# A change to a kernel

A Trainium2 kernel in raw Bass. Each change is traced through the code before it is run; then its result is given, and at the end why.

## The inputs

From the reference program:

~~~python
D_MODEL = 1024
BATCH = 1
SEQ = 256
DEPTH = 2
DEC_BATCH = 1
DEC_SEQ = 512
PAST_LEN = 128
GRID_W = 64
HEAD_DIM = 64
AXIAL_DIM = HEAD_DIM // 2
GQA_HEADS = 8
GQA_KV_HEADS = 2
GQA_GROUP = GQA_HEADS // GQA_KV_HEADS
DIFF_HEADS = 4
DIFF_V_DIM = 2 * HEAD_DIM
GQA_Q = GQA_HEADS * HEAD_DIM
GQA_KV = GQA_KV_HEADS * HEAD_DIM
DIFF_QK = DIFF_HEADS * 2 * HEAD_DIM
DIFF_V = DIFF_HEADS * DIFF_V_DIM
MIX_WIDTH = GQA_Q + DIFF_V
IN_WIDTH = GQA_Q + 2 * GQA_KV + 2 * DIFF_QK + DIFF_V
SPLITS = (GQA_Q, GQA_Q + GQA_KV, GQA_Q + 2 * GQA_KV, GQA_Q + 2 * GQA_KV + DIFF_QK, GQA_Q + 2 * GQA_KV + 2 * DIFF_QK)
D_FF = ((8 * D_MODEL + 3 * 256 - 1) // (3 * 256)) * 256
ROPE_THETA = 10000.0
Q_BLOCK = 128
NORM_EPS = 1e-6
DIFF_NORM_EPS = 1e-5
kernel_name = "hybrid_gqa_axial_diffattn_encoder"
_drawn_inputs = setup_inputs
def setup_inputs(seed: int = 0) -> dict:
    key = jax.random.key(seed)
    ks = jax.random.split(key, 18)
    f32 = jnp.float32
    def gain(k, shape):
        return 1.0 + 0.02 * jax.random.normal(k, shape, f32)
    return {
        "x_prompt": jax.random.normal(ks[0], (BATCH, SEQ, D_MODEL), f32),
        "x_sample": jax.random.normal(ks[1], (DEC_BATCH, DEC_SEQ, D_MODEL), f32),
        "w_in": jax.random.normal(ks[2], (DEPTH, D_MODEL, IN_WIDTH), f32) * D_MODEL ** -0.5,
        "w_out": jax.random.normal(ks[3], (DEPTH, MIX_WIDTH, D_MODEL), f32) * MIX_WIDTH ** -0.5,
        "attn_norm": gain(ks[4], (DEPTH, D_MODEL)),
        "gqa_q_norm": gain(ks[5], (DEPTH, HEAD_DIM)),
        "gqa_k_norm": gain(ks[6], (DEPTH, HEAD_DIM)),
        "diff_lambda_q1": 0.1 * jax.random.normal(ks[7], (DEPTH, HEAD_DIM), f32),
        "diff_lambda_k1": 0.1 * jax.random.normal(ks[8], (DEPTH, HEAD_DIM), f32),
        "diff_lambda_q2": 0.1 * jax.random.normal(ks[9], (DEPTH, HEAD_DIM), f32),
        "diff_lambda_k2": 0.1 * jax.random.normal(ks[10], (DEPTH, HEAD_DIM), f32),
        "diff_sub_norm": gain(ks[11], (DEPTH, DIFF_V_DIM)),
        "ffn_norm": gain(ks[12], (DEPTH, D_MODEL)),
        "w_gate_up": jax.random.normal(ks[13], (DEPTH, D_MODEL, 2 * D_FF), f32) * D_MODEL ** -0.5,
        "w_down": jax.random.normal(ks[14], (DEPTH, D_FF, D_MODEL), f32) * D_FF ** -0.5,
        "final_norm": gain(ks[15], (D_MODEL,)),
    }
def setup_inputs(seed=0):
    import zlib
    import numpy as np
    out = dict(_drawn_inputs(seed))
    spreads = {}
    factors = {'gqa_q_norm': 8.0,
     'gqa_k_norm': 8.0,
     'diff_lambda_q2': 4.136,
     'diff_sub_norm': 3.656,
     'ffn_norm': 3.2,
     'final_norm': 2.842}
    for name, (base, spread) in spreads.items():
        noise = np.random.default_rng([zlib.crc32(name.encode()), seed]).standard_normal(out[name].shape)
        drawn = base * np.exp(spread * noise) if base else spread * noise
        out[name] = __import__('jax').numpy.asarray(drawn.astype(out[name].dtype))
    for name, factor in factors.items():
        out[name] = (out[name] * factor).astype(out[name].dtype)
    return out
~~~

## The kernel

This version passes the check below. Parts that the changes do not touch are left out, as marked.

~~~python
import concourse.bass as bass
from concourse import mybir
from contextlib import ExitStack
F32 = mybir.dt.float32
# ... lines 5 to 10 stand in the diff
P = 128
D = 1024
KT = D // P
T_PROMPT, T_SAMPLE = 2, 4
T = T_PROMPT + T_SAMPLE
TOK = T * P
HALF_TOK = TOK // 2
L = 2
HD = 64
DIFF_V = 512
FF = 2816
# ... lines 22 to 24 left out
COLS = 512
PROJ = [(512, 256, 4, 2), (0, 512, 2, 8), (768, 512, 2, 8), (1280, 512, 2, 8), (1792, 512, 2, 0)]
G_KV, G_Q, G_DQ, G_DK, G_DV = range(5)
# ... lines 28 to 33 left out
OUT_R = 4
# ... lines 35 to 41 left out
SPLIT = 2
assert CHUNKS % RAW == 0
GROUPS = [2, 4, 4, 4, 4, 4]
FIRST = [sum(GROUPS[:_g]) for _g in range(len(GROUPS))]
# ... lines 46 to 48 left out
RING = 8
RING_SLOT = [4, 5, 6, 7, 0, 1, 2, 3]
BANK_X, BANK_Y, BANK_Z = (0, 3), (1, 4), (2, 5)
# ... lines 52 to 59 left out
def operand(j, product):
    if j == 0:
        return OUT_R + {1: 0, 2: 1, 5: 4, 6: 5, 7: 7, 4: 9, 3: 10}[product]
    if j == 1 and product in (1, 2, 5, 6):
        return OUT_R + {1: 2, 2: 3, 5: 6, 6: 8}[product]
    if j == FT - 1:
        return stage_start(j) + {1: 0, 2: 2, 5: 3, 6: 4, 7: 6, 4: 8, 3: 9}[product]
    if product in (1, 2, 5, 6):
        return stage_start(j) + {1: 0, 2: 2, 5: 3, 6: 6}[product]
    if j == FT - 2:
        return stage_start(FT - 1) + {7: 1, 4: 5, 3: 7}[product]
    return stage_start(j + 1) + {7: 1, 4: 4, 3: 5}[product]
def group_of(j):
    g = max(i for i, f in enumerate(FIRST) if f <= j)
    return g, j - FIRST[g]
# ... lines 75 to 78 left out
OPERANDS = OUT_R + 7 * FT + 2 * FT
PRODUCT_1 = [operand(_j, 1) for _j in range(FT)]
# ... lines 81 to 103 left out
SOURCE = {}
for _j in range(FT):
    _gs, _us = (0, 1) if _j % 2 else (2, 3)
    SOURCE[operand(_j, 1)] = (_gs, ("gate", _j), 0, None)
    SOURCE[operand(_j, 2)] = (_gs, ("gate", _j), COLS, None)
    SOURCE[operand(_j, 5)] = (_gs, ("gate", _j), 0, combination(_j, 0))
    SOURCE[operand(_j, 6)] = (_gs, ("gate", _j), 0, combination(_j, 2))
    SOURCE[operand(_j, 7)] = (_us, ("up", _j), 0, combination(_j, 1))
    SOURCE[operand(_j, 4)] = (_gs, ("gate", _j), COLS, combination(_j, 3))
    SOURCE[operand(_j, 3)] = (_us, ("up", _j), COLS, None)
# ... lines 114 to 125 left out
BLOCKS = [(A11, 0), (A12, 0), (A11, 1), (A12, 1), (S1, 0), (A22, 0), (S2, 0), (S3, 0), (S4, 0), (A22, 1), (S1, 1),
# ... lines 127 to 129 left out
BLOCK_BANK = [5 + _e % 3 if _e < 15 else 6 + _e % 2 for _e in range(len(BLOCKS))]
BLOCK_BEFORE = [max([_i for _i in range(_e) if BLOCK_BANK[_i] == BLOCK_BANK[_e]], default=None) for _e in range(len(BLOCKS))]
def mixed_at(e):
    p, t = divmod(e, 6)
    if e < GROUPED:
# ... lines 135 to 140 stand in the diff
    return (0, T_PROMPT * P, t) if t < T_PROMPT else (T_PROMPT * P, T_SAMPLE * P, t - T_PROMPT)
def build(nc, x_prompt, x_sample, w_in, w_out, gqa_q_norm, gqa_k_norm, lam_vectors, sub_gains, gains, w_gate_up,
          w_down, ident_c, rope_c, laminit_c, y_prompt, y_sample):
    ctx = ExitStack()
    with ctx:
        def sb(name, shape, dt=F32, where=ctx):
            return where.enter_context(nc.sbuf_tensor(name, shape, dt))
        class Signal:
            def __init__(self, name, per, credit=0):
                self.sem = ctx.enter_context(nc.semaphore(name))
                self.per, self.credit = per, credit
# ... lines 152 to 162 stand in the diff
        probT = stage[:, 4:6, :].bitcast(F16).rearrange("p h (s k q) -> p h s k q", s=2, q=P)
        gain = sb("gain", [P, D])
        ident = sb("ident", [P, P])
# ... lines 166 to 173 stand in the diff
        lam_dif = sb("lam_dif", [P, L])
        lam_s = sb("lam_s", [P, 2, L])
        laminit = sb("laminit", [P, 2, L])
# ... lines 177 to 179 left out
        sub_all = sb("sub_all", [P, L])
# ... lines 181 to 193 left out
        ratio = sb("ratio", [P, T])
        eps_row = sb("eps_row", [P, T])
# ... lines 196 to 207 stand in the diff
            k_lo = sb("k_lo", [P, TOK], F32R, attn)
            mix = sb("mix", [P, T, P], F32, attn)
        lam_in = qkT[:, 0, 0:4 * L * HD].rearrange("p (i l d) -> p i l d", i=4, l=L)
# ... lines 211 to 221 stand in the diff
            actT_lo = sb("actT_lo", [P, GROUP, TOK], F32R, ffn)
        stage_flat = stage[:, :, :].rearrange("p t c -> p (t c)")
        def tile_part(j, i):
            at0 = (j % 2) * 4 * HALF_TOK + i * HALF_TOK
            return stage_flat[:, at0:at0 + HALF_TOK]
        def gate_pair(j):
            at0 = (j % 2) * 4 * HALF_TOK
            return stage_flat[:, at0:at0 + 2 * HALF_TOK]
        def up_pair(j):
            at0 = (j % 2) * 4 * HALF_TOK + 2 * HALF_TOK
            return stage_flat[:, at0:at0 + 2 * HALF_TOK]
        S1_AT = [HALF_TOK, HALF_TOK + COLS, 5 * HALF_TOK]
        def s1_row(p):
            return stage_flat[:, S1_AT[p]:S1_AT[p] + COLS]
        def block_of(b):
            if b < 3:
# ... lines 238 to 244 stand in the diff
            s = RING_SLOT[r % RING]
            if s == 7:
                return ring7_hi[:, :], ring7_lo[:, :]
            if s == 6:
                return ring6_hi[:, :], ring6_lo[:, :]
            if s >= 4:
                return x_hi[s - 4][:, :], x_lo[s - 4][:, :]
            cols = slice(s % 2 * COLS, (s % 2 + 1) * COLS)
            return w_hi[s // 2][:, cols], w_lo[s // 2][:, cols]
# ... lines 254 to 257 left out
        bank = ctx.enter_context(nc.psum_tensor("bank", [P, 8, 512], F32))
# ... lines 259 to 266 left out
        ident_loaded = Signal("ident_loaded", 0)
# ... lines 268 to 273 stand in the diff
        w_used = Signal("w_used", CHUNKS_IN - len(PROJ) + 2)
# ... lines 275 to 277 left out
        x_added = Signal("x_added", (4 + 2 * len(GROUPS)) * T)
# ... lines 279 to 332 left out
        ff_hi = Signal("ff_hi", OPERANDS)
        ff_lo = Signal("ff_lo", OPERANDS)
# ... lines 335 to 343 left out
        silu1_done = Signal("silu1_done", FT)
        silu2_done = Signal("silu2_done", FT)
        act_ready = Signal("act_ready", FT)
# ... lines 347 to 376 left out
        def at(i, n=1):
            return bass.ds(i, n)
        PARTS = (slice(0, T_PROMPT * P), slice(T_PROMPT * P, TOK))
# ... lines 380 to 385 stand in the diff
                x_sample[0, (t - T_PROMPT) * P:(t - T_PROMPT + 1) * P, :]
            engine.dma_start(x[:, t, :], src).then_inc(x_loaded[t].sem, 16)
        def row(ap):
            return ap.partition_broadcast(P)
        @block.sync
        def _(sp):
            load_x(sp, 0)
            sp.dma_start(ident[:, :], ident_c).then_inc(ident_loaded.sem, 16)
            def load(l, n, src, k, cols):
                if n < RAW and l:
                    sp.wait_ge(ff_lo.sem, ff_lo.at(l - 1, operand(FT - 1, 3 if n else 4)))
                elif n >= CHUNKS - RAW:
                    sp.wait_ge(ff_lo.sem, ff_lo.at(l, 2 * (n - CHUNKS + RAW) + 1))
# ... lines 399 to 448 left out
            for t in range(T):
                dst = y_prompt[0, t * P:(t + 1) * P, :] if t < T_PROMPT else \
                    y_sample[0, (t - T_PROMPT) * P:(t - T_PROMPT + 1) * P, :]
                sp.wait_ge(h_ready.sem, h_ready.at(L, t))
# ... lines 453 to 456 left out
        def _(pool):
            def lambda_loads():
                pool.dma_start(lam_in[:, :, :, :].rearrange("p i l d -> p (i l d)"),
                               row(lam_vectors.rearrange("i l d -> (i l d)"))).then_inc(lam_loaded.sem, 16)
                pool.dma_start(laminit[:, :, :], laminit_c).then_inc(laminit_loaded.sem, 16)
            def later_loads():
                for i, src in enumerate((gqa_q_norm, gqa_k_norm)):
                    pool.dma_start(qk_gain[:, i, :, :].rearrange("p l d -> p (l d)"),
                                   row(src.rearrange("l d -> (l d)"))).then_inc(const_loaded.sem, 16)
                pool.dma_start(sub_all[:, :], sub_gains).then_inc(const_loaded.sem, 16)
# ... lines 467 to 472 stand in the diff
                pool.wait_ge(mean_ready.sem, mean_ready.at(l, e))
                pool.tensor_tensor(out, mean, neg_half[:, 0:out.shape[1]], ALU.pow).then_inc(out_ready.sem, 1)
            def row_rms(l, m, t):
                e = T + POS[t] if m else t
                c = slice(t, t + 1)
                inverse_rms(l, e, ss[:, c], ss_done, ms[:, c], ms_done, rstd[:, c], rstd_done, eps_col[:, 0:1])
            def norm(l, m):
                for t in range(T):
                    row_rms(l, m, t)
                    if l == 0 and t == 3:
# ... lines 483 to 488 stand in the diff
                pool.tensor_tensor(r2[:, 0:COLS], r2[:, COLS:D], r1[:, 0:COLS], ALU.subtract).then_inc(s34_done.sem, 1)
            def fourth_row(l, p):
                r1 = h_rows[:, p, :]
                pool.wait_ge(block_tr.sem, block_tr.at(l, EVENT[A12, p]))
                pool.tensor_tensor(r1[:, COLS:D], r1[:, COLS:D], r1[:, 0:COLS],
                                   ALU.subtract).then_inc(s34_done.sem, 1)
            def first_combinations(l, j):
                gs, us = (0, 1) if j % 2 else (2, 3)
                gate, up = raw_of(gs), raw_of(us)
                pool.wait_ge(ff_loaded[us].sem, loaded(l, us, ("up", j)))
                pool.wait_ge(ff_lo.sem, ff_lo.at(l, operand(j, 1)))
                pool.tensor_tensor(gate[:, 0:COLS], up[:, 0:COLS], gate[:, 0:COLS],
                                   ALU.subtract).then_inc(t_done.sem, 1)
                pool.wait_ge(t_done.sem, t_done.at(l, combination(j, 0)))
                pool.tensor_tensor(up[:, 0:COLS], up[:, COLS:2 * COLS], up[:, 0:COLS],
                                   ALU.subtract).then_inc(t_done.sem, 1)
# ... lines 505 to 514 left out
            def split_low(l, p, part, i, b):
                cols = PARTS[part]
                hi, lo = ((q_hi, q_lo), (k_hi, k_lo))[i]
# ... lines 518 to 520 left out
            def split_both(l, p, part, i, b):
                cols = PARTS[part]
                hi = (q_hi, k_hi)[i]
# ... lines 524 to 526 left out
            def chunk_low(l, n):
                pool.wait_ge(w_hi_done.sem, w_hi_done.at(l, n))
                pool.tensor_tensor(w_lo[n % SPLIT][:, :], w_raw[n % RAW][:, :], w_hi[n % SPLIT][:, :].bitcast(F32),
                                   ALU.subtract).then_inc(w_lo_done.sem, 1)
            def split_chunk(l, n):
                pool.wait_ge(w_loaded[n % RAW].sem, (l * (CHUNKS // RAW) + n // RAW + 1) * 16)
                pool.wait_ge(USED[n - SPLIT][0].sem, USED[n - SPLIT][0].at(l, USED[n - SPLIT][1]))
                pool.tensor_copy(w_hi[n % SPLIT][:, :], w_raw[n % RAW][:, :]).then_inc(w_hi_done.sem, 1)
                chunk_low(l, n)
            def head_rms(l, p, t):
# ... lines 537 to 541 left out
                pool.tensor_scalar(mix[:, t, :], mix[:, t, :], orstd[:, c], None, ALU.mult).then_inc(mix_diff.sem, 1)
            pool.wait_ge(pool_consts.sem, 2)
            for l in range(L):
                norm(l, 0)
                if l == 0:
                    later_loads()
# ... lines 548 to 553 stand in the diff
                        e = g * T + t
                        b = t % 2
                        if e >= 2:
# ... lines 557 to 562 stand in the diff
                for p in range(4):
                    for part in range(2):
# ... lines 565 to 589 left out
                third_row(l, 2)
                fourth_row(l, 2)
# ... lines 592 to 597 stand in the diff
            def high(l, n0, turn, used, event):
                act.wait_ge(w_loaded[n0 % RAW].sem, (l * (CHUNKS // RAW) + (turn + 1)) * 16)
                if used is not None:
                    act.wait_ge(used.sem, used.at(l, event))
                act.activation(w_hi[n0 % SPLIT][:, :], w_raw[n0 % RAW][:, :], ACT.Copy).then_inc(w_hi_done.sem, 1)
            def high_at(l, n):
                if n < SPLIT:
# ... lines 605 to 608 left out
            def output_high(l, r):
                n = CHUNKS_IN + 4 + r // 2
                act.wait_ge(w_loaded[n % RAW].sem, (l * (CHUNKS // RAW) + n // RAW + 1) * 16)
                act.activation(ring_of(r)[0], w_raw[n % RAW][:, r % 2 * COLS:(r % 2 + 1) * COLS],
                               ACT.Copy).then_inc(ff_hi.sem, 1)
            def operand_high(l, r):
                s, what, off, made = SOURCE[r]
                act.wait_ge(ff_loaded[s].sem, loaded(l, s, what))
                if made is not None:
                    act.wait_ge(t_done.sem, t_done.at(l, made))
                if r < RING - 1:
                    act.wait_ge(late_used.sem, late_used.at(l, r - OUT_R))
                elif r == RING - 1:
                    act.wait_ge(out_done.sem, out_done.at(l, 2 * T - 2))
                elif r - RING == OUT_R - 1:
# ... lines 624 to 630 stand in the diff
            act.wait_ge(pool_consts.sem, 1)
            act.activation(hms[:, 0, :], neg_half[:, :], ACT.Exp)
# ... lines 633 to 705 left out
            def keep_p1(l, j):
                act.wait_ge(ff_used.sem, ff_used.at(l, USED_AT[operand(j, 1)] - 1))
                if j >= 2:
                    act.wait_ge(actT_lo_done.sem, actT_lo_done.at(l, j - 2))
                act.activation(tile_part(j, 0), bank[:, BANK_X[j % 2], 0:HALF_TOK], ACT.Copy).then_inc(p1_kept.sem, 1)
            def keep_u2(l, j):
                act.wait_ge(ff_used.sem, ff_used.at(l, USED_AT[operand(j, 6)] - 1))
                if j >= 2:
                    act.wait_ge(act_ready.sem, act_ready.at(l, j - 2))
                act.activation(tile_part(j, 2), bank[:, BANK_X[j % 2], 0:HALF_TOK], ACT.Copy).then_inc(u2_kept.sem, 1)
            def keep_u3(l, j):
                act.wait_ge(ff_used.sem, ff_used.at(l, USED_AT[operand(j, 7)] - 1))
# ... lines 718 to 730 stand in the diff
                    g, kk = group_of(j - GROUP)
                    act.wait_ge(ff_used.sem, ff_used.at(l, USED_AT[down_operand(g, 1, kk)] - 1))
                act.wait_ge(act_ready.sem, act_ready.at(l, j))
                act.activation(actT_hi[:, k, :], gate_pair(j), ACT.Copy).then_inc(actT_hi_done.sem, 1)
            def copy_qkT(l, g, t):
# ... lines 736 to 738 left out
                act.activation(qkT[:, b0:b0 + nb, t * P:(t + 1) * P],
                               bank[:, BANK_T + t % 2, 0:nb * P].rearrange("p (k q) -> p k q", q=P), ACT.Copy,
                               scale=HD ** -0.5 if g in (G_Q, G_DQ) else 1.0).then_inc(qkT_done.sem, 1)
# ... lines 742 to 769 left out
            def exp(l, e, t, h):
                S = seq_of(t)[1]
# ... lines 772 to 775 left out
            def split_high(part, dst, b):
                cols = PARTS[part]
# ... lines 778 to 783 left out
            def probT_high(l, e, t, h, b, scale):
                nk = seq_of(t)[1] // P
                act.wait_ge(pT_tr[h].sem, pT_tr[h].at(l, e))
                act.activation(probT[:, b, 0, 0:nk, :],
                               bank[:, BANK_PT + b, 0:nk * P].rearrange("p (k q) -> p k q", q=P), ACT.Copy,
                               scale=scale).then_inc(pT_hi[h].sem, 1)
# ... lines 790 to 797 left out
            def squares(l, p, t):
                act.wait_ge(o_done.sem, o_done.at(l, p * T + t))
                b = t % 2
                act.activation(headsq[:, b * P:(b + 1) * P], bank[:, BANK_O, 0:P], ACT.Square,
                               scale=1 / 8, accum_out=oss[:, t:t + 1]).then_inc(oss_done.sem, 1)
# ... lines 803 to 830 left out
            for l in range(L):
# ... lines 832 to 836 left out
                for g, (_, _, k, _) in enumerate(PROJ):
                    for c in range(KT // k):
# ... lines 839 to 842 left out
                        if g and c == 2:
                            for t in range(T):
# ... lines 845 to 850 stand in the diff
                        if c == KT // k - 1:
# ... lines 852 to 930 left out
        def _(dve):
# ... lines 932 to 947 left out
            def first_combinations(l, j):
# ... lines 949 to 951 left out
                dve.wait_ge(ff_lo.sem, ff_lo.at(l, operand(j, 1)))
                dve.tensor_tensor(gate[:, 0:COLS], up[:, 0:COLS], gate[:, 0:COLS],
                                   ALU.subtract).then_inc(t_done.sem, 1)
                dve.wait_ge(t_done.sem, t_done.at(l, combination(j, 0)))
                dve.tensor_tensor(up[:, 0:COLS], up[:, COLS:2 * COLS], up[:, 0:COLS],
                                   ALU.subtract).then_inc(t_done.sem, 1)
            def second_combinations(l, j):
                gs, us = (0, 1) if j % 2 else (2, 3)
                gate, up = raw_of(gs), raw_of(us)
                dve.wait_ge(ff_lo.sem, ff_lo.at(l, operand(j, 5)))
                if j == 1:
                    dve.wait_ge(t_done.sem, t_done.at(l, combination(0, 3)))
                dve.tensor_tensor(gate[:, 0:COLS], up[:, COLS:2 * COLS], gate[:, 0:COLS],
                                   ALU.subtract).then_inc(t_done.sem, 1)
                dve.wait_ge(t_done.sem, t_done.at(l, combination(j, 2)))
# ... lines 967 to 987 stand in the diff
                dve.wait_ge(h_ready.sem, h_ready.at(l, T + POS[p + 3]))
# ... lines 989 to 991 left out
                dve.tensor_tensor(r1[:, 0:COLS], s1_row(p), r1[:, 0:COLS], ALU.subtract).then_inc(s12_done.sem, 1)
            def gate_first(l, j):
                dve.wait_ge(ff_used.sem, ff_used.at(l, USED_AT[operand(j, 2)] - 1))
                dve.wait_ge(p1_kept.sem, p1_kept.at(l, j))
                dve.tensor_tensor(tile_part(j, 0), tile_part(j, 0), bank[:, BANK_Z[j % 2], 0:HALF_TOK],
                                  ALU.add).then_inc(c11_done.sem, 1)
            def up_second(l, j):
                dve.wait_ge(ff_used.sem, ff_used.at(l, USED_AT[operand(j, 5)] - 1))
                dve.wait_ge(u3_kept.sem, u3_kept.at(l, j))
                dve.tensor_tensor(tile_part(j, 3), tile_part(j, 3), bank[:, BANK_Y[j % 2], 0:HALF_TOK],
                                  ALU.add).then_inc(c22_done.sem, 1)
            def up_first(l, j):
                dve.wait_ge(ff_used.sem, ff_used.at(l, USED_AT[operand(j, 3)] - 1))
                dve.wait_ge(u2_kept.sem, u2_kept.at(l, j))
                dve.tensor_tensor(tile_part(j, 2), tile_part(j, 2), bank[:, BANK_Y[j % 2], 0:HALF_TOK],
                                  ALU.add).then_inc(c12_done.sem, 1)
            def gated(l, j):
# ... lines 1009 to 1015 stand in the diff
                dve.tensor_tensor(actT_lo[:, k, :], gate_pair(j), actT_hi[:, k, :].bitcast(F32),
                                  ALU.subtract).then_inc(actT_lo_done.sem, 1)
            def transposed_low(l, t):
                for b in range(2):
                    e = 2 * t + b
                    dve.wait_ge(hT_hi_done.sem, hT_hi_done.at(l, e))
                    dst = (slice(None), slice(4 * b, 4 * b + 4), slice(t * P, (t + 1) * P))
                    dve.tensor_tensor(hT_lo[dst], bank[:, BANK_T + b, :].rearrange("p (k q) -> p k q", q=P),
                                      hT_hi[dst].bitcast(F32), ALU.subtract).then_inc(hT_lo_done.sem, 1)
            def add_down(l, g, c, t):
                o = down_order(c).index(t)
                dve.wait_ge(ff_used.sem, ff_used.at(l, USED_AT[down_operand(g, c, GROUPS[g] - 1)] - T + o))
# ... lines 1028 to 1038 left out
            def value_rest(l, g, t):
                e = t if g == G_KV else T + t
                cols, src, rest = value_place(g, t)
# ... lines 1042 to 1045 left out
            def third_part(l, g, t):
                e = t if g == G_KV else T + t
                cols, _, rest = value_place(g, t)
# ... lines 1049 to 1079 left out
            def rotate(l, g, t):
# ... lines 1081 to 1085 left out
                if g < 2:
# ... lines 1087 to 1089 left out
                    groups, half = 2, HD // 4
                else:
                    dve.wait_ge(copied.sem, copied.at(l, e - 2 * T))
                    cos, sin = rope[:, 0, pos, :], rope[:, 1, pos, :]
                    groups, half = 1, HD // 2
# ... lines 1095 to 1112 left out
            def row_max(l, e, t):
                S = seq_of(t)[1]
# ... lines 1115 to 1125 left out
            def combine(l, p, t):
                S = seq_of(t)[1]
# ... lines 1128 to 1138 left out
            def mixT_low(l, p, part, gqa, e=0):
                t0, n = (0, 2) if part == 0 else (2, 4)
                dve.wait_ge(mixT_hi_done.sem, mixT_hi_done.at(l, p * 2 + part))
                cols = slice(t0 * P, (t0 + n) * P)
                dst, hi = one(hT_lo[:, at(p), cols]), one(hT_hi[:, at(p), cols]).bitcast(F32)
# ... lines 1144 to 1237 left out
            for l in range(L):
# ... lines 1239 to 1249 left out
                for g, (_, _, k, _) in enumerate(PROJ):
                    for c in range(KT // k):
# ... lines 1252 to 1254 left out
                            continue
# ... lines 1256 to 1261 stand in the diff
                            low(l, n + 2, n + 2)
# ... lines 1263 to 1339 left out
                for j in range(2, FT - 1):
# ... lines 1341 to 1354 left out
                    if g is not None:
# ... lines 1356 to 1361 stand in the diff
                s = stage_start(FT - 1)
# ... lines 1363 to 1402 left out
        def _(pe):
# ... lines 1404 to 1443 left out
            def rows_product(l, t, n0, k, kt0, cols, srcT, first, last):
                hi, lo = chunk(n0, k)
# ... lines 1446 to 1451 left out
            def scores(l, e, split=None):
                t = e % T
                k0, S, _ = seq_of(t)
# ... lines 1455 to 1480 left out
            def product(t, out, b, vcol, width):
                k0, S, _ = seq_of(t)
# ... lines 1483 to 1521 left out
            def fill(l, m):
                f, half = divmod(m, 2)
# ... lines 1524 to 1533 left out
                hi, lo = chunk(n, 2)
# ... lines 1535 to 1559 left out
            for l in range(L):
                def proj_product(g, t, c, n):
                    _, cols, k, _ = PROJ[g]
# ... lines 1563 to 1628 left out
                def output_unit(u):
# ... lines 1630 to 1633 left out
                    for k in range(4, KT):
                        if c == 0:
                            b_hi, b_lo = ring_of(k - 4)
                            if u == 0:
                                pe.wait_ge(ff_lo.sem, ff_lo.at(l, k - 4))
                        else:
                            n = SPLIT_CHUNKS - 2 + (k - 4) // 2
                            b_hi, b_lo = [ap[:, k % 2, :] for ap in chunk(n, 2)]
# ... lines 1642 to 1678 left out
                transpose_block(l, 12)
                transpose_block(l, 13)
# ... lines 1681 to 1687 stand in the diff
                    for k in range(4):
                        cols = slice(k * P, (k + 1) * P)
                        begin, end = first and k == 0, k == 3
                        pe.matmul(o, b_hi[:, cols], a_hi[:, k, :], start=begin, stop=False,
                                  skip_group_check=True)
                        pe.matmul(o, b_hi[:, cols], a_lo[:, k, :], start=False, stop=False,
                                  skip_group_check=True)
                        last = pe.matmul(o, b_lo[:, cols], a_hi[:, k, :], start=False, stop=end,
# ... lines 1696 to 1749 left out
                def down(g):
                    n = GROUPS[g]
                    j = FIRST[g] + n - 1
                    for c in range(2):
                        for k in range(n):
                            r = down_operand(g, c, k)
                            s = (FIRST[g] + k) % GROUP
                            b_hi, b_lo = ring_of(r)
# ... lines 1758 to 1791 left out
                def last_down(t):
# ... lines 1793 to 1795 left out
                    for i, (c, k) in enumerate(order):
                        r = down_operand(LAST_G, c, k)
                        s = (FIRST[LAST_G] + k) % GROUP
                        b_hi, b_lo = ring_of(r)
# ... lines 1800 to 1893 left out
~~~

## The check

Each version is built for the chip and then run in the instruction-level simulator with its race detector on. The run must end, and the outputs must be finite and agree with the reference within bounds. A version can fail by a data race, a semaphore race, a deadlock, NaN or inf, wrong values, a read of memory that it has not written, or a refusal by the build. The simulator fills memory that was never written with NaN and refuses most reads of bytes that still belong to an earlier tile. The race detector takes semaphore waits and drains, with what follows from them, as order. Queue order serves between TensorE's matmuls and transposes, except in the row-tile case below; on another engine it does not order a compute instruction's write after an earlier compute instruction's read, whatever the distance. It also counts as data races, when nothing orders them, two engines on one PSUM bank and 32-partition quadrant, reads included; two matmuls from different row tiles of one tiling mode into one bank and quadrant; and two Pool instructions in which different Q7 cores both read or both write the same 16 partitions, the cores being counted from each operand's start partition. A wait on an engine's compute instruction covers its earlier compute instructions. Most reads of SBUF or PSUM bytes last written under another tensor's name are refused, padding included.

## Change 1, to the kernel above

~~~diff
--- before.py
+++ after.py
@@ -5,6 +5,7 @@
 F32R = mybir.dt.float32r
 BF16 = mybir.dt.bfloat16
 F16 = mybir.dt.float16
+I32 = mybir.dt.int32
 ALU = mybir.AluOpType
 ACT = mybir.ActivationFunctionType
 AX = mybir.AxisListType
@@ -135,6 +136,14 @@
         return (p, 0) if t == 3 else (p - 1, 1) if t == 1 and p else None
     return (PAIRS // 2 - 1, 1) if e == GROUPED else (p, 0) if t == 4 else (p - 1, 1) if t == 2 and p > PAIRS // 2 else None
 BLOCK_AT = {b: max(e for e, (bb, _) in enumerate(BLOCKS) if bb == b) for b in range(7)}
+PROBE_BUFS = 3
+PROBE_ROWS = 2
+PROBES = 2 * KT // PROBE_ROWS
+EARLY_PROBES = 2
+EXPONENT = 0x7F800000
+SMALLEST = 2.0 ** -40
+GAIN_UNIT = 2.0 ** -7
+WEIGHT_UNIT = 2.0 ** -12
 P_SCALE = 2.0 ** 14
 MAP_SCALE = 2.0 ** 6
 def seq_of(t):
@@ -152,11 +161,17 @@
             def at(self, l, k):
                 return l * self.per + (self.credit + 1 + k)
         x = sb("x", [P, T, D])
-        hT_hi = sb("hT_hi", [P, KT, TOK], F32R)
-        hT_lo = sb("hT_lo", [P, KT, TOK], F32R)
+        with ExitStack() as wide:
+            hT_hi = sb("hT_hi", [P, KT, TOK], F32R, wide)
+            hT_lo = sb("hT_lo", [P, KT, TOK], F32R, wide)
+        half_hi = sb("half_hi", [P, KT, 2 * TOK], F16)
+        half_lo = sb("half_lo", [P, KT, 2 * TOK], F16)
         w_raw = [sb(f"w_raw{s}", [P, 1024]) for s in range(RAW)]
-        w_hi = [sb(f"w_hi{s}", [P, 1024], F32R) for s in range(SPLIT)]
-        w_lo = [sb(f"w_lo{s}", [P, 1024], F32R) for s in range(SPLIT)]
+        with ExitStack() as wide:
+            w_hi = [sb(f"w_hi{s}", [P, 1024], F32R, wide) for s in range(SPLIT)]
+            w_lo = [sb(f"w_lo{s}", [P, 1024], F32R, wide) for s in range(SPLIT)]
+        w16_hi = [sb(f"w16_hi{s}", [P, 2048], F16) for s in range(SPLIT)]
+        w16_lo = [sb(f"w16_lo{s}", [P, 2048], F16) for s in range(SPLIT)]
         stage = sb("stage", [P, T, COLS])
         h_row = stage[:, :, :].rearrange("p (s a) c -> p s (a c)", a=2)
         prob = stage[:, 0:4, :].rearrange("p (b h) c -> p b h c", h=2)
@@ -166,8 +181,11 @@
         rope = sb("rope", [P, 4, 4, HD])
         with ExitStack() as rotary:
             rope_g = sb("rope_g", [P, 4, 4, HD], F32, rotary)
-        ring6_hi = sb("ring6_hi", [P, COLS], F32R)
-        ring6_lo = sb("ring6_lo", [P, COLS], F32R)
+        with ExitStack() as wide:
+            ring6_hi = sb("ring6_hi", [P, COLS], F32R, wide)
+            ring6_lo = sb("ring6_lo", [P, COLS], F32R, wide)
+        ring6_16_hi = sb("ring6_16_hi", [P, 2 * COLS], F16)
+        ring6_16_lo = sb("ring6_16_lo", [P, 2 * COLS], F16)
         qk_gain = sb("qk_gain", [P, 2, L, HD])
         lam_sum = sb("lam_sum", [P, 2, L])
         lam_exp = sb("lam_exp", [P, 2, L])
@@ -196,12 +214,27 @@
         oss = sb("oss", [P, T])
         oms = sb("oms", [P, T])
         orstd = sb("orstd", [P, T])
+        exponent = sb("exponent", [P, 1], I32)
+        peak_part = sb("peak_part", [P, PROBES])
+        row_peak = sb("row_peak", [P, 1])
+        all_peaks = sb("all_peaks", [P, 2, P])
+        w_peak = sb("w_peak", [P, 1])
+        g_peak = sb("g_peak", [P, 1])
+        w_unit = sb("w_unit", [P, L, len(GROUPS)])
+        w_scale = sb("w_scale", [P, L, len(GROUPS)])
+        unscale = sb("unscale", [P, L, len(GROUPS)])
+        g_unit = sb("g_unit", [P, L])
+        g_scale = sb("g_scale", [P, L])
         with ExitStack() as rotated:
             xn = sb("xn", [P, COLS], F32, rotated)
-        ring7_lo = sb("ring7_lo", [P, COLS], F32R)
+        with ExitStack() as wide:
+            ring7_lo = sb("ring7_lo", [P, COLS], F32R, wide)
+        ring7_16_lo = sb("ring7_16_lo", [P, 2 * COLS], F16)
         with ExitStack() as attn:
             qkT = sb("qkT", [P, 14, TOK], F32, attn)
             v = [sb(f"v{i}", [P, T, 640], BF16, attn) for i in range(3)]
+            with ExitStack() as probing:
+                probe_a = sb("probe_a", [P, PROBE_BUFS, 2 * COLS], F32, probing)
             q_hi = sb("q_hi", [P, TOK], F32R, attn)
             q_lo = sb("q_lo", [P, TOK], F32R, attn)
             k_hi = sb("k_hi", [P, TOK], F32R, attn)
@@ -211,11 +244,16 @@
         lam_prod = qkT[:, 1, 0:2 * L * HD].rearrange("p (s l d) -> p s l d", s=2, l=L)
         with ExitStack() as ffn:
             x_raw = [sb(f"x_raw{s}", [P, 1024], F32, ffn) for s in range(2)]
-            x_hi = [sb(f"x_hi{s}", [P, COLS], F32R, ffn) for s in range(2)]
-            x_lo = [sb(f"x_lo{s}", [P, COLS], F32R, ffn) for s in range(2)]
-            ring7_hi = sb("ring7_hi", [P, COLS], F32R, ffn)
-            early_hi = sb("early_hi", [P, 3, 4, HALF_TOK], F32R, ffn)
-            early_lo = sb("early_lo", [P, 3, 4, HALF_TOK], F32R, ffn)
+            with ExitStack() as wide:
+                x_hi = [sb(f"x_hi{s}", [P, COLS], F32R, wide) for s in range(2)]
+                x_lo = [sb(f"x_lo{s}", [P, COLS], F32R, wide) for s in range(2)]
+                ring7_hi = sb("ring7_hi", [P, COLS], F32R, wide)
+            x16_hi = [sb(f"x16_hi{s}", [P, 2 * COLS], F16, ffn) for s in range(2)]
+            x16_lo = [sb(f"x16_lo{s}", [P, 2 * COLS], F16, ffn) for s in range(2)]
+            ring7_16_hi = sb("ring7_16_hi", [P, 2 * COLS], F16, ffn)
+            early_hi = sb("early_hi", [P, 3, 4, HALF_TOK], F16, ffn)
+            early_lo = sb("early_lo", [P, 3, 4, HALF_TOK], F16, ffn)
+            probe_f = sb("probe_f", [P, PROBE_BUFS, 2 * COLS], F32, ffn)
             with ExitStack() as norm_rows:
                 h_rows = sb("h_rows", [P, T, D], F32, norm_rows)
             actT_hi = sb("actT_hi", [P, GROUP, TOK], F32R, ffn)
@@ -238,7 +276,17 @@
                 return early_hi[:, b, :, :], early_lo[:, b, :, :]
             ks = slice(4 * (b % 2 == S3 % 2), 4 * (b % 2 == S3 % 2) + 4)
             cols = slice(HALF_TOK * (b >= A22), HALF_TOK * (b >= A22) + HALF_TOK)
-            return hT_hi[:, ks, cols], hT_lo[:, ks, cols]
+            return half_hi[:, ks, cols], half_lo[:, ks, cols]
+        def half_of(r):
+            s = RING_SLOT[r % RING]
+            if s == 7:
+                return ring7_16_hi[:, 0:COLS], ring7_16_lo[:, 0:COLS]
+            if s == 6:
+                return ring6_16_hi[:, 0:COLS], ring6_16_lo[:, 0:COLS]
+            if s >= 4:
+                return x16_hi[s - 4][:, 0:COLS], x16_lo[s - 4][:, 0:COLS]
+            cols = slice(s % 2 * 2 * COLS, s % 2 * 2 * COLS + COLS)
+            return w16_hi[s // 2][:, cols], w16_lo[s // 2][:, cols]
         def raw_of(s):
             return w_raw[s] if s < RAW else x_raw[s - RAW]
         def ring_of(r):
@@ -268,6 +316,15 @@
         x_loaded = [Signal(f"x_loaded{t}", 0) for t in range(T)]
         first_gain_loaded = Signal("first_gain_loaded", 0)
         gain_loaded = Signal("gain_loaded", 2)
+        probe_loaded = [Signal(f"probe_loaded{b}", 0) for b in range(PROBE_BUFS)]
+        probe_seen = Signal("probe_seen", PROBES * len(GROUPS))
+        row_peak_done = Signal("row_peak_done", len(GROUPS))
+        peak_sent = Signal("peak_sent", 0)
+        peaks_back = [Signal(f"peaks_back{b}", 0) for b in range(2)]
+        exponent_ready = Signal("exponent_ready", 0)
+        g_step = Signal("g_step", 5)
+        w_step = Signal("w_step", 4 * len(GROUPS))
+        w_scaled = Signal("w_scaled", len(GROUPS))
         w_loaded = [Signal(f"w_loaded{s}", CHUNKS // RAW) for s in range(RAW)]
         w_hi_done = Signal("w_hi_done", SPLIT_CHUNKS)
         w_lo_done = Signal("w_lo_done", SPLIT_CHUNKS)
@@ -380,6 +437,8 @@
         win = w_in.rearrange("l (k p) c -> l p k c", p=P)
         wout = w_out.rearrange("l (k p) c -> l p k c", p=P)
         wgu = w_gate_up.rearrange("l (k p) c -> l p k c", p=P)
+        wgu_rows = w_gate_up.rearrange("l (p k) c -> l p k c", p=P)
+        peaks = nc.dram_tensor("peaks", (L * len(GROUPS), P), F32, kind="Internal").ap()
         wdn = w_down.rearrange("l (k p) c -> l p k c", p=P)
         def load_x(engine, t):
             src = x_prompt[0, t * P:(t + 1) * P, :] if t < T_PROMPT else \
@@ -467,6 +526,7 @@
                 pool.dma_start(rope[:, :, :, :], rope_c).then_inc(const_loaded.sem, 16)
             pool.memset(neg_half[:, :], -0.5).then_inc(pool_consts.sem, 1)
             pool.memset(eps_col[:, :], EPS).then_inc(pool_consts.sem, 1)
+            pool.memset(exponent[:, :], EXPONENT).then_inc(exponent_ready.sem, 1)
             def inverse_rms(l, e, sums, sums_ready, mean, mean_ready, out, out_ready, eps):
                 pool.wait_ge(sums_ready.sem, sums_ready.at(l, e))
                 pool.tensor_tensor(mean, sums, eps, ALU.add).then_inc(mean_ready.sem, 1)
@@ -483,6 +543,24 @@
                         lambda_loads()
                         pool.wait_ge(w_lo_done.sem, w_lo_done.at(l, 0))
                         chunk_low(l, 1)
+            def probe_load(l, g, i):
+                m = (l * len(GROUPS) + g) * PROBES + i
+                half, k0 = divmod(i * PROBE_ROWS, KT)
+                c0, n = half * FF + FIRST[g] * P, GROUPS[g] * P
+                if m >= PROBE_BUFS:
+                    pool.wait_ge(probe_seen.sem, m - PROBE_BUFS + 1)
+                buf = probe_a if g < EARLY_PROBES else probe_f
+                pool.dma_start(buf[:, m % PROBE_BUFS, 0:PROBE_ROWS * n].rearrange("p (k c) -> p k c", k=PROBE_ROWS),
+                               wgu_rows[at(l), :, k0:k0 + PROBE_ROWS, c0:c0 + n].rearrange(
+                                   "l p k c -> (l p) k c")).then_inc(probe_loaded[m % PROBE_BUFS].sem, 16)
+            def share_peak(l, g):
+                e = l * len(GROUPS) + g
+                pool.wait_ge(row_peak_done.sem, row_peak_done.at(l, g))
+                pool.dma_start(peaks[e:e + 1, :].rearrange("o p -> p o"), row_peak[:, :]).then_inc(peak_sent.sem, 16)
+                pool.wait_ge(peak_sent.sem, (e + 1) * 16)
+                if e >= 2:
+                    pool.wait_ge(w_scaled.sem, e - 1)
+                pool.dma_start(all_peaks[:, e % 2, :], row(peaks[e, :])).then_inc(peaks_back[e % 2].sem, 16)
             def third_row(l, p):
                 r1, r2 = h_rows[:, p, :], h_rows[:, p + 3, :]
                 pool.wait_ge(s12_done.sem, s12_done.at(l, 2 * p + 1))
@@ -548,6 +626,8 @@
                 pool.wait_ge(h_ready.sem, h_ready.at(l, T - 1))
                 pool.dma_start(gain[:, :],
                                row(gains[at(l * 2 + 1), :].rearrange("o c -> (o c)"))).then_inc(gain_loaded.sem, 16)
+                for i in range(PROBE_BUFS):
+                    probe_load(l, 0, i)
                 for g in range(2):
                     heads = PROJ[g][3]
                     for t in range(T):
@@ -557,6 +637,12 @@
                             pool.wait_ge(scaled.sem, scaled.at(l, e - 2))
                         inverse_rms(l, e, hss[:, b, 0:heads], hss_done, hms[:, b, 0:heads], hms_done,
                                     hrstd[:, b, 0:heads], hrstd_done, eps_col[:, 0:heads])
+                for g in range(EARLY_PROBES):
+                    for i in range(PROBE_BUFS if g == 0 else 0, PROBES):
+                        probe_load(l, g, i)
+                    if g:
+                        share_peak(l, g - 1)
+                share_peak(l, EARLY_PROBES - 1)
                 for part in range(2):
                     split_low(l, 0, part, 0, 0)
                     split_low(l, 0, part, 1, 8)
@@ -592,6 +678,10 @@
                 pool.wait_ge(h_ready.sem, h_ready.at(l, 2 * T - 1))
                 pool.dma_start(gain[:, :],
                                row(gains[at(l * 2 + 2), :].rearrange("o c -> (o c)"))).then_inc(gain_loaded.sem, 16)
+                for g in range(EARLY_PROBES, len(GROUPS)):
+                    for i in range(PROBES):
+                        probe_load(l, g, i)
+                    share_peak(l, g)
             norm(L, 0)
         @block.scalar
         def _(act):
@@ -624,7 +714,14 @@
                     act.wait_ge(out_done.sem, out_done.at(l, 2 * T - 1))
                 else:
                     act.wait_ge(ff_used.sem, ff_used.at(l, USED_AT[r - RING] - 1))
-                act.activation(ring_of(r)[0], raw_of(s)[:, off:off + COLS], ACT.Copy).then_inc(ff_hi.sem, 1)
+                if what[0] == "down":
+                    act.activation(ring_of(r)[0], raw_of(s)[:, off:off + COLS], ACT.Copy).then_inc(ff_hi.sem, 1)
+                    return
+                g = group_of(what[1])[0]
+                if r == operand(FIRST[g], 1):
+                    act.wait_ge(w_scaled.sem, w_scaled.at(l, g))
+                act.activation(half_of(r)[0], raw_of(s)[:, off:off + COLS], ACT.Copy,
+                               scale=w_scale[:, l, g:g + 1]).then_inc(ff_hi.sem, 1)
             act.dma_start(gain[:, :], row(gains[0, :])).then_inc(first_gain_loaded.sem, 16)
             for t in range(1, 3):
                 load_x(act, t)
@@ -718,13 +815,16 @@
                 act.activation(tile_part(j, 3), bank[:, BANK_X[j % 2], 0:HALF_TOK], ACT.Copy).then_inc(u3_kept.sem, 1)
             def silu_first(l, j):
                 act.wait_ge(c11_done.sem, c11_done.at(l, j))
-                act.activation(tile_part(j, 0), tile_part(j, 0), ACT.Silu).then_inc(silu1_done.sem, 1)
+                g = group_of(j)[0]
+                act.activation(tile_part(j, 0), tile_part(j, 0), ACT.Silu,
+                               scale=unscale[:, l, g:g + 1]).then_inc(silu1_done.sem, 1)
             def silu_second(l, j):
                 act.wait_ge(ff_used.sem, ff_used.at(l, USED_AT[operand(j, 4)] - 1))
                 if j >= 2:
                     act.wait_ge(actT_lo_done.sem, actT_lo_done.at(l, j - 2))
-                act.activation(tile_part(j, 1), bank[:, BANK_X[j % 2], 0:HALF_TOK],
-                               ACT.Silu).then_inc(silu2_done.sem, 1)
+                g = group_of(j)[0]
+                act.activation(tile_part(j, 1), bank[:, BANK_X[j % 2], 0:HALF_TOK], ACT.Silu,
+                               scale=unscale[:, l, g:g + 1]).then_inc(silu2_done.sem, 1)
             def act_high(l, j):
                 k = j % GROUP
                 if j >= GROUP:
@@ -845,6 +945,7 @@
                                 copy_qkT(l, g - 1, t)
                         if g == G_DV and c == 1:
                             act.wait_ge(qkT_done.sem, qkT_done.at(l, 2 * T - 1))
+                            act.wait_ge(probe_seen.sem, probe_seen.at(l, EARLY_PROBES * PROBES - 1))
                             for part in range(2):
                                 split_high(part, q_hi, 0)
                                 split_high(part, k_hi, 8)
@@ -967,21 +1068,72 @@
                 dve.wait_ge(ff_lo.sem, ff_lo.at(l, operand(j, 2)))
                 dve.tensor_tensor(gate[:, COLS:2 * COLS], gate[:, COLS:2 * COLS], gate[:, 0:COLS],
                                    ALU.subtract).then_inc(t_done.sem, 1)
+            def probe_peak(l, g, i):
+                m = (l * len(GROUPS) + g) * PROBES + i
+                buf = probe_a if g < EARLY_PROBES else probe_f
+                dve.wait_ge(probe_loaded[m % PROBE_BUFS].sem, (m // PROBE_BUFS + 1) * 16)
+                dve.tensor_reduce(peak_part[:, i:i + 1], buf[:, m % PROBE_BUFS, 0:PROBE_ROWS * GROUPS[g] * P], AX.X,
+                                  ALU.max, apply_absolute_value=True).then_inc(probe_seen.sem, 1)
+                if i == PROBES - 1:
+                    dve.wait_ge(probe_seen.sem, m + 1)
+                    if m >= PROBES:
+                        dve.wait_ge(peak_sent.sem, m // PROBES * 16)
+                    dve.tensor_reduce(row_peak[:, :], peak_part[:, :], AX.X, ALU.max).then_inc(row_peak_done.sem, 1)
+            def gain_scale(l):
+                dve.wait_ge(exponent_ready.sem, 1)
+                dve.wait_ge(gain_loaded.sem, (l * 2 + 1) * 16)
+                dve.tensor_reduce(g_peak[:, :], gain[:, :], AX.X, ALU.max,
+                                  apply_absolute_value=True).then_inc(g_step.sem, 1)
+                dve.wait_ge(g_step.sem, g_step.at(l, 0))
+                dve.tensor_scalar(g_peak[:, :], g_peak[:, :], SMALLEST, GAIN_UNIT, ALU.max,
+                                  ALU.mult).then_inc(g_step.sem, 1)
+                dve.wait_ge(g_step.sem, g_step.at(l, 1))
+                dve.tensor_tensor(g_unit[:, l:l + 1].bitcast(I32), g_peak[:, :].bitcast(I32), exponent[:, :],
+                                  ALU.bitwise_and).then_inc(g_step.sem, 1)
+                dve.wait_ge(g_step.sem, g_step.at(l, 2))
+                dve.reciprocal(g_scale[:, l:l + 1], g_unit[:, l:l + 1]).then_inc(g_step.sem, 1)
+                dve.wait_ge(g_step.sem, g_step.at(l, 3))
+                dve.tensor_scalar(gain[:, :], gain[:, :], g_scale[:, l:l + 1], None, ALU.mult).then_inc(g_step.sem, 1)
+            def weight_scale(l, g):
+                own = slice(g, g + 1)
+                e = l * len(GROUPS) + g
+                dve.wait_ge(peaks_back[e % 2].sem, (e // 2 + 1) * 16)
+                dve.tensor_reduce(w_peak[:, :], all_peaks[:, e % 2, :], AX.X, ALU.max).then_inc(w_step.sem, 1)
+                dve.wait_ge(w_step.sem, w_step.at(l, 4 * g))
+                dve.tensor_scalar(w_peak[:, :], w_peak[:, :], SMALLEST, WEIGHT_UNIT, ALU.max,
+                                  ALU.mult).then_inc(w_step.sem, 1)
+                dve.wait_ge(w_step.sem, w_step.at(l, 4 * g + 1))
+                dve.tensor_tensor(w_unit[:, l, own].bitcast(I32), w_peak[:, :].bitcast(I32), exponent[:, :],
+                                  ALU.bitwise_and).then_inc(w_step.sem, 1)
+                dve.wait_ge(w_step.sem, w_step.at(l, 4 * g + 2))
+                dve.tensor_tensor(unscale[:, l, own], w_unit[:, l, own], g_unit[:, l:l + 1],
+                                  ALU.mult).then_inc(w_step.sem, 1)
+                dve.reciprocal(w_scale[:, l, own], w_unit[:, l, own]).then_inc(w_scaled.sem, 1)
+                dve.wait_ge(w_step.sem, w_step.at(l, 4 * g + 3))
+                dve.wait_ge(w_scaled.sem, w_scaled.at(l, g))
             def operand_low(l, r):
                 s, off = (r // 2 % RAW, r % 2 * COLS) if r < OUT_R else (SOURCE[r][0], SOURCE[r][2])
-                hi, lo = ring_of(r)
                 dve.wait_ge(ff_hi.sem, ff_hi.at(l, r))
-                dve.tensor_tensor(lo, raw_of(s)[:, off:off + COLS], hi.bitcast(F32),
-                                  ALU.subtract).then_inc(ff_lo.sem, 1)
+                if r < OUT_R or SOURCE[r][1][0] == "down":
+                    hi, lo = ring_of(r)
+                    dve.tensor_tensor(lo, raw_of(s)[:, off:off + COLS], hi.bitcast(F32),
+                                      ALU.subtract).then_inc(ff_lo.sem, 1)
+                else:
+                    g = group_of(SOURCE[r][1][1])[0]
+                    hi, lo = half_of(r)
+                    dve.scalar_tensor_tensor(lo, raw_of(s)[:, off:off + COLS], w_scale[:, l, g:g + 1], hi, ALU.mult,
+                                             ALU.subtract).then_inc(ff_lo.sem, 1)
                 if r in PRODUCT_1[2:]:
                     first_combinations(l, PRODUCT_1.index(r))
+                    if PRODUCT_1.index(r) + 2 in FIRST[EARLY_PROBES:]:
+                        weight_scale(l, FIRST.index(PRODUCT_1.index(r) + 2))
                 elif r in PRODUCT_5[1:]:
                     second_combinations(l, PRODUCT_5.index(r))
             def block_low(l, e):
                 b, p = BLOCKS[e]
                 hi, lo = [h[:, :, p * P:(p + 1) * P] for h in block_of(b)]
                 dve.wait_ge(block_hi.sem, block_hi.at(l, e))
-                dve.tensor_tensor(lo, bank[:, BLOCK_BANK[e], :].rearrange("p (k q) -> p k q", q=P), hi.bitcast(F32),
+                dve.tensor_tensor(lo, bank[:, BLOCK_BANK[e], :].rearrange("p (k q) -> p k q", q=P), hi,
                                   ALU.subtract).then_inc(block_lo.sem, 1)
             def early_rows(l, p):
                 r1, r2 = h_rows[:, p, :], h_rows[:, p + 3, :]
@@ -1009,7 +1161,9 @@
                 dve.wait_ge(c12_done.sem, c12_done.at(l, j))
                 dve.wait_ge(silu1_done.sem, silu1_done.at(l, j))
                 dve.wait_ge(silu2_done.sem, silu2_done.at(l, j))
-                dve.tensor_tensor(gate_pair(j), gate_pair(j), up_pair(j), ALU.mult).then_inc(act_ready.sem, 1)
+                g = group_of(j)[0]
+                dve.scalar_tensor_tensor(gate_pair(j), up_pair(j), unscale[:, l, g:g + 1], gate_pair(j), ALU.mult,
+                                         ALU.mult).then_inc(act_ready.sem, 1)
             def act_low(l, j):
                 k = j % GROUP
                 dve.wait_ge(actT_hi_done.sem, actT_hi_done.at(l, j))
@@ -1256,6 +1410,14 @@
                         if g and c < 3:
                             rotate(l, g - 1, 2 * c)
                             rotate(l, g - 1, 2 * c + 1)
+                        if g in (G_DQ, G_DK):
+                            for i in range(2):
+                                probe_peak(l, g - G_DQ, 2 * c + i)
+                        if g == G_DV and c == 0:
+                            gain_scale(l)
+                        if g == G_DV and c == 3:
+                            for i in range(EARLY_PROBES):
+                                weight_scale(l, i)
                         if c == KT // k - 1:
                             read_projection(l, g)
                         if n + 2 < CHUNKS_IN:
@@ -1356,6 +1518,9 @@
                         n = GROUPS[g]
                         for i in range(2 * n):
                             operand_low(l, s + (11 + i))
+                            if g + 2 < len(GROUPS):
+                                for k in range(PROBES // (2 * n)):
+                                    probe_peak(l, g + 2, i * PROBES // (2 * n) + k)
                             if i % n == n - 1:
                                 for t in down_order(i // n):
                                     add_down(l, g, i // n, t)
@@ -1681,7 +1846,7 @@
                 transpose_block(l, 14)
                 def tile_product(j, product, out, block, first):
                     r = operand(j, product)
-                    b_hi, b_lo = ring_of(r)
+                    b_hi, b_lo = half_of(r)
                     a_hi, a_lo = block_of(block)
                     pe.wait_ge(ff_lo.sem, ff_lo.at(l, r))
                     o = bank[:, out[j % 2], 0:HALF_TOK]
~~~

### Trace

1. Hunks in order.
- Constants: `PROBES = 2*8//2 = 8`, `EARLY_PROBES = 2`, units 2^-7 and 2^-12.
- `hT_*`, `w_hi/lo`, `ring6_*`, `ring7_*`, `x_hi/lo` get F16 names on the same bytes. `early_*` become F16. `probe_a`, `probe_f` and small scale tiles are new.
- `block_of` returns `half_*`; `half_of` is new.
- Twelve semaphores; a DRAM tensor `peaks`.
- Pool: `exponent` memset, `probe_load`, `share_peak`, and their calls.
- ACT: scaled F16 high parts, scaled Silu, a `probe_seen` wait before `split_high`.
- DVE: `probe_peak`, `gain_scale`, `weight_scale`, scaled low parts and gating.
- PE: `tile_product` reads `half_of`.

2. Aliased layouts. Is an F16 tile where its F32R twin was? `half_hi` is 8*1536*2 = 24576 B and `hT_hi` is 8*768*4 = 24576 B. `w16_hi` is 4096 B; slot columns start at `s % 2 * 2 * COLS` = 1024 elements = 2048 B, as in `ring_of`. The x and ring tiles are 2048 B each, opened in the same order. `ring_of` (down) and `half_of` (gate/up) operands share a slot only across r and r-8, and ACT waits `ff_used` before rewriting. Each operand is written and read under one name. Closed.

3. Space. FFN: `early_*` shrink by 18432 B, `probe_f` adds 12288 B, so that branch falls 6144 B. In attention, `probe_a` is 3*4096 = 12288 B, exactly over q_hi, q_lo, k_hi, k_lo (4*3072). Permanent additions are about 1.3 KiB plus padding. Little risk.

4. Can `probe_a` collide with its overlay? The layer-1 loads follow `h_ready.at(l, T - 1)`, which follows all rows of x, hence the last down products that read the actT bytes there. On the other side ACT waits `probe_seen.at(l, 15)` before `split_high` writes q_hi, and Pool's low parts follow the high parts. The `probe_f` loads follow `h_ready.at(l, 2 * T - 1)`, after attention has released qkT and v. Both sides hold.

5. Probe ring. m=0,1,2 fill slots 0,1,2; m=3 waits `probe_seen` >= 1; m=47 waits 45; layer 1 begins at m=48, slot 0, waiting 46. DVE waits `(m // 3 + 1) * 16`: 16 for m=0, 32 for m=3. At most one DMA per slot semaphore is in flight, as the Trainium skill's DMA page demands of in-flight buffers. Width: n=256 gives 512 columns, n=512 gives 1024, the slot's size. Gate and up are both visited: i=0..3 is half 0, i=4..7 half 1.

6. Peak exchange. `row_peak` goes to `peaks[e]`, Pool waits `(e + 1) * 16`, then broadcasts it back. DVE rewrites `row_peak` only after `m // PROBES * 16`, which is e completed sends. The `all_peaks` slot for e waits `w_scaled` >= e-1, that is, index e-2 finished. For e=6 this is 5, already reached in layer 0. Ordered.

7. Is `peak_part` rewritten before the final reduce has read it? Queue order does not order a write after a read on DVE, and `probe_loaded` for m=8 only implies `probe_seen` >= 6. Between G_DQ c=3 and G_DK c=0's first probe stands `rotate(l, 1, 0)`-style work (`rotate(l, g - 1, 2 * c)` comes first), a dependent arithmetic chain whose inner waits are left out. From group 1 on, `weight_scale` intervenes: it waits `peaks_back`, which follows `row_peak_done`. For later groups likewise. The first boundary, group 0 to 1, rests on unprinted DVE waits; no printed line breaks it.

8. Deadlock in the projection phase? Pool issues three loads, then both `inverse_rms` groups, which DVE's rotates need, then the remaining loads. DVE reduces eight probes in G_DQ and eight in G_DK. The group-1 row reduce waits `peak_sent` >= 16; Pool reaches `share_peak(l, 0)` after load m=15, which needs `probe_seen` >= 13, reached before that reduce. `weight_scale` at G_DV c=3 needs only both shares. No cycle.

9. Deadlock in the FFN? `FIRST` = 0,2,6,10,14,18. Scales for group 2 are made after operand(4,1), group 3 after operand(8,1). Their probes run inside down(0) and down(1) on DVE. Group 0's last tile finishes its products in stage 2, group 1's in stage 6, so a down step at the end of those stages comes before 4 or 8. The line choosing g per stage is left out; the offset of two fits that placement. Pool has only probe loads and shares in that time.

10. Does ACT read `w_scale` too early? The wait sits at `operand(FIRST[g], 1)`, the first operand of a group: the previous tile's late operands start at `stage_start(j) + 1` and belong to g-1. `unscale` is written before the `reciprocal` that increments `w_scaled`, so Silu is covered.

11. Ranges. `peak & exponent` gives a power of two: scaled weights lie below 8192, and four-term sums below 32768. The gain lies below 256; a normalized row of about 5 summed four times stays near 5000. Both fit F16, and hi plus lo keep about 22 bits. Silu gets `unscale`, and the up part gets it in `gated`: (up*unscale)*gate. Values agree. Neither 2^-40 floor is reached.

12. Operand legality. `tensor_reduce` runs along X; `bitwise_and` has I32 views, and raw-bit mode makes it exact. 0x7F800000 = 255*2^23 is exact in fp32. ACT scale is a [P,1] pointer, which the Trainium skill's ScalarE page permits alongside immediates. F16 is written to SBUF only. All operands start at partition 0.

13. The half-width columns move blocks. Old A22 piece p lay on token p+3's bytes; now it starts at 768+256p. For p=0 that is token 1's bytes, for p=1 token 2's (1024..1279). Can output matmuls still be reading `hT_hi` there? Event 5, (A22,0), follows (A11,1), whose transpose needs row 1 finished. Event 9, (A22,1), follows S1..S4 of p=0 and needs row 4; whether token 2's products precede it on PE is in left-out lines. If they do, `block_tr` covers them. Several dependent events precede event 9, which favours PE having issued token 2 by then. First-half pieces lie on tokens 0 and 1. This stays the main open place.

14. `gain_scale` rewrites `gain` after `gain_loaded` and after norm 0 has finished. Its last increment has no direct waiter, but later DVE waits in `weight_scale` cover it.

15. Weighing. No printed line produces a failure. The riskiest access is the compressed block write over other tokens' `hT` bytes, closed for event 5 by the order in `BLOCKS` and only probably for event 9. A data race there is the likeliest fault; the forecast is a pass.

Verdict before the run: it passes the check (chance of passing: 66 in 100).

### Result

The version passed the check. It also gave the right result on a Trainium2 chip.

## Why change 1 passed

A near version failed with a data race:

~~~text
RaceCondition: Single-core race (core 0)
READ(all_peaks) without proper synchronization with prior op WRITE(all_peaks) that updates peaks_back to 32, but this READ only waited on peaks_back >= 16. The prior op is SDMA packets on SWDGE queue 0 (qPoolDynamic) engines 0,1,2,3,4,5,6,7,8,9,10,11,12,13,14,15 (#26 on engine 0).
Prior Instruction I-573 :  PL DMACopy wait:S[peak_sent]>=32 out=[dt.float32@all_peaks_set:[[128, 128], [1, 128]]] in=[dt.float32@peaks_set+128:[[0, 128], [1, 128]]] queue=qPoolDynamic mode=Copy oob_is_err=True cce_op=AluOpType.bypass single_packet=False ant_dge_precooked=False  update:S[peaks_back]+=16
[cut]
~~~

From that version to this one:

~~~diff
--- before.py
+++ after.py
@@ -218,5 +218,5 @@
         peak_part = sb("peak_part", [P, PROBES])
         row_peak = sb("row_peak", [P, 1])
-        all_peaks = sb("all_peaks", [P, P])
+        all_peaks = sb("all_peaks", [P, 2, P])
         w_peak = sb("w_peak", [P, 1])
         g_peak = sb("g_peak", [P, 1])
@@ -321,5 +321,5 @@
         row_peak_done = Signal("row_peak_done", len(GROUPS))
         peak_sent = Signal("peak_sent", 0)
-        peaks_back = Signal("peaks_back", 0)
+        peaks_back = [Signal(f"peaks_back{b}", 0) for b in range(2)]
         exponent_ready = Signal("exponent_ready", 0)
         g_step = Signal("g_step", 5)
@@ -559,5 +559,7 @@
                 pool.dma_start(peaks[e:e + 1, :].rearrange("o p -> p o"), row_peak[:, :]).then_inc(peak_sent.sem, 16)
                 pool.wait_ge(peak_sent.sem, (e + 1) * 16)
-                pool.dma_start(all_peaks[:, :], row(peaks[e, :])).then_inc(peaks_back.sem, 16)
+                if e >= 2:
+                    pool.wait_ge(w_scaled.sem, e - 1)
+                pool.dma_start(all_peaks[:, e % 2, :], row(peaks[e, :])).then_inc(peaks_back[e % 2].sem, 16)
             def third_row(l, p):
                 r1, r2 = h_rows[:, p, :], h_rows[:, p + 3, :]
@@ -1095,6 +1097,7 @@
             def weight_scale(l, g):
                 own = slice(g, g + 1)
-                dve.wait_ge(peaks_back.sem, (l * len(GROUPS) + g + 1) * 16)
-                dve.tensor_reduce(w_peak[:, :], all_peaks[:, :], AX.X, ALU.max).then_inc(w_step.sem, 1)
+                e = l * len(GROUPS) + g
+                dve.wait_ge(peaks_back[e % 2].sem, (e // 2 + 1) * 16)
+                dve.tensor_reduce(w_peak[:, :], all_peaks[:, e % 2, :], AX.X, ALU.max).then_inc(w_step.sem, 1)
                 dve.wait_ge(w_step.sem, w_step.at(l, 4 * g))
                 dve.tensor_scalar(w_peak[:, :], w_peak[:, :], SMALLEST, WEIGHT_UNIT, ALU.max,
~~~

The easiest place to break is the return of the peaks. Pool runs `share_peak(l, 0)` and `share_peak(l, 1)` with no wait between them on DVE's read of the first (the second waits for its own `row_peak_done` and `peak_sent`), while DVE reads both only later, in `weight_scale(l, i)` at `g == G_DV and c == 3`. So two broadcasts can have landed, or be in flight, before the first read.

Here e=0 and e=1 use `all_peaks[:, e % 2, :]` and separate `peaks_back[e % 2]`. From e=2, `pool.wait_ge(w_scaled.sem, e - 1)` holds the refill until `weight_scale` of e-2, which read the same slot, has incremented `w_scaled`. For e=2 that is 1, and `peaks_back[0]` then goes from 16 to 32.

The near version had one `[P, P]` tile, one semaphore and no such wait. Its message shows I-573, waiting `peak_sent`>=32 with source `peaks_set+128`, that is e=1, raising `peaks_back` to 32, while the read waited only for 16: the group 0 reduce against the group 1 write. The rule is in the message: a wait for 16 does not order the second write. The Trainium skill's DMA page adds that two DMAs in flight on one semaphore can mix their completions. Wrong peaks on a chip from that version: not run.

The trace in hindsight. Step 6 decided it, with the `w_scaled` wait for e-2; it leaves unsaid that both early shares can land before any read, which two slots and two semaphores separate.

Step 7 is false in "`rotate(l, 1, 0)`-style work": at `G_DK`, g is 3, so the call is `rotate(l, 2, 0)`. Step 3's "about 1.3 KiB" is also off: the small permanent tiles sum to 1232 B, about 1.2 KiB, and nothing rests on it. Its close on `peak_part` rested on left-out waits. Step 13 rested on left-out PE order, and step 9 on a left-out choice of group per stage. The pass settles these three for the simulator: no race and no deadlock. Step 15 placed the greatest risk in the block writes, not in `all_peaks`, where the near version failed.

To carry over. When a DMA refills a buffer that another engine reads, count how many refills are issued before the first read, and check that each has its own slot, and its own semaphore where two in flight could fill a wait meant for one, with a wait on the reader before a slot is reused.
